# A change to a kernel

A Trainium2 kernel in raw Bass. Each change is traced through the code before it is run; then its result is given, and at the end why.

## The inputs

From the reference program:

~~~python
D_MODEL = 2048
BATCH = 1
SEQ = 1024
DEPTH = 1
DEC_BATCH = 8
DEC_SEQ = 16
PAST_LEN = 512
CHUNK = 64
Q_BLOCK = 128
EPS = 1e-6
D_CONV = D_MODEL // 2
CONV_WIDTH = 3
D_ATTN = D_MODEL - D_CONV
N_HEADS = 8
HEAD_DIM = D_ATTN // (2 * N_HEADS)
V_DIM = 2 * HEAD_DIM
D_PROJ = 3 * D_CONV + 3 * D_ATTN
SPLITS = (D_CONV, 2 * D_CONV, 3 * D_CONV, 3 * D_CONV + D_ATTN, 3 * D_CONV + 2 * D_ATTN)
N_GROUPS = 4
EXPERTS_PER_GROUP = 8
N_EXPERTS = N_GROUPS * EXPERTS_PER_GROUP
TOP_K = 2
D_EXPERT = 512
kernel_name = "hymba_conv_diffattn_hiermoe_stream_step"
_drawn_inputs = setup_inputs
def setup_inputs(seed: int = 0) -> dict:
    key = jax.random.key(seed)
    ks = jax.random.split(key, 24)
    nrm = lambda k, s, sc: jax.random.normal(k, s, jnp.float32) * sc
    L = DEPTH
    return {
        "x_prompt": nrm(ks[0], (BATCH, SEQ, D_MODEL), 1.0),
        "x_sample": nrm(ks[1], (DEC_BATCH, DEC_SEQ, D_MODEL), 1.0),
        "cache_k": nrm(ks[2], (L, DEC_BATCH, PAST_LEN, N_HEADS, 2, HEAD_DIM), 1.0),
        "cache_v": nrm(ks[3], (L, DEC_BATCH, PAST_LEN, N_HEADS, V_DIM), 1.0),
        "state_conv": nrm(ks[4], (L, DEC_BATCH, CONV_WIDTH - 1, D_CONV), 1.0),
        "norm_mix": 1.0 + nrm(ks[5], (L, D_MODEL), 0.02),
        "w_in": nrm(ks[6], (L, D_MODEL, D_PROJ), D_MODEL ** -0.5),
        "conv_w": nrm(ks[7], (L, CONV_WIDTH, D_CONV), CONV_WIDTH ** -0.5),
        "lambda_q1": nrm(ks[8], (L, HEAD_DIM), 0.1),
        "lambda_k1": nrm(ks[9], (L, HEAD_DIM), 0.1),
        "lambda_q2": nrm(ks[10], (L, HEAD_DIM), 0.1),
        "lambda_k2": nrm(ks[11], (L, HEAD_DIM), 0.1),
        "head_norm": 1.0 + nrm(ks[12], (L, V_DIM), 0.02),
        "w_out": nrm(ks[13], (L, D_MODEL, D_MODEL), D_MODEL ** -0.5),
        "norm_ffn": 1.0 + nrm(ks[14], (L, D_MODEL), 0.02),
        "w_router_group": nrm(ks[15], (L, D_MODEL, N_GROUPS), D_MODEL ** -0.5),
        "b_router_group": nrm(ks[16], (L, N_GROUPS), 0.01),
        "w_router_expert": nrm(ks[17], (L, D_MODEL, N_EXPERTS), D_MODEL ** -0.5),
        "b_router_expert": nrm(ks[18], (L, N_EXPERTS), 0.01),
        "w_expert_in": nrm(ks[19], (L, N_EXPERTS, D_MODEL, 2 * D_EXPERT), D_MODEL ** -0.5),
        "w_expert_out": nrm(ks[20], (L, N_EXPERTS, D_EXPERT, D_MODEL), D_EXPERT ** -0.5),
        "norm_final": 1.0 + nrm(ks[21], (D_MODEL,), 0.02),
    }
def setup_inputs(seed=0):
    import zlib
    import numpy as np
    out = dict(_drawn_inputs(seed))
    spreads = {}
    factors = {'lambda_k1': 6.625,
     'lambda_q2': 6.894,
     'head_norm': 9.5,
     'b_router_group': 15.372,
     'b_router_expert': 14.56,
     'norm_final': 7.59,
     'norm_ffn': 3.838}
    for name, (base, spread) in spreads.items():
        noise = np.random.default_rng([zlib.crc32(name.encode()), seed]).standard_normal(out[name].shape)
        drawn = base * np.exp(spread * noise) if base else spread * noise
        out[name] = __import__('jax').numpy.asarray(drawn.astype(out[name].dtype))
    for name, factor in factors.items():
        out[name] = (out[name] * factor).astype(out[name].dtype)
    return out
~~~

## The kernel

This version passes the check below. Parts that the changes do not touch are left out, as marked.

~~~python
from contextlib import ExitStack
import numpy as np
import concourse.bass as bass
from concourse import mybir
F32 = mybir.dt.float32
F32R = mybir.dt.float32r
I32 = mybir.dt.int32
U32 = mybir.dt.uint32
ALU = mybir.AluOpType
ACT = mybir.ActivationFunctionType
AX = mybir.AxisListType
ds = bass.ds
P = 128
D = 2048
PROMPT = 1024
STREAMS = 8
NEW = 16
PAST = 512
TOK = PROMPT + STREAMS * NEW
NT = TOK // P
KT = D // P
HALF = KT // 2
NB = 3
BLK = TOK // NB
DC = D // 2
CH = DC // P
HEADS = 8
DH = 64
VD = 128
SCALE = DH ** -0.5
LAM_INIT = 0.8 - 0.6
EPS = 1e-6
MASKED = -1e30
GROUPS = 4
PER = 8
EXPERTS = GROUPS * PER
# ... lines 37 to 43 left out
class Ctx:
    def __init__(self, nc, io):
        self.nc, self.io, self.in_use = nc, io, []
        self.passed = nc.alloc_semaphore("passed")
    def sem(self, name):
        self.in_use.append(self.nc.alloc_semaphore(name))
        return self.in_use[-1]
# ... lines 51 to 54 left out
    def start_at_one(self, eng, *sems):
        for sem in sems:
            eng.sem_inc(sem, 1)
    def hold(self, eng):
        eng.sem_inc(self.passed, 1)
    def sems(self, name, n):
        return [self.sem(f"{name}{i}") for i in range(n)]
def phase_norm(c, hT_hi, hT_lo):
    nc, io, sem = c.nc, c.io, c.sem
    SL = 3
    with ExitStack() as mem:
        x = mem.enter_context(nc.sbuf_tensor("n_x", [P, SL, D], F32))
        g = mem.enter_context(nc.sbuf_tensor("n_g", [P, D], F32))
        ssq = mem.enter_context(nc.sbuf_tensor("n_ssq", [P, SL], F32))
        rstd = mem.enter_context(nc.sbuf_tensor("n_rstd", [P, SL], F32))
        small = mem.enter_context(nc.sbuf_tensor("n_small", [19, DC], F32))
        junk = mem.enter_context(nc.psum_tensor("n_junk", [P, D], F32))
        tp = mem.enter_context(nc.psum_tensor("n_tp", [P, 4, 512], F32))
        x_loaded = c.sems("n_x_loaded", SL)
        x_done = c.sems("n_x_done", SL)
        g_loaded, squared, ms_done = sem("n_g_loaded"), sem("n_squared"), sem("n_ms_done")
        small_loaded, small_turned, small_kept = sem("n_small_loaded"), sem("n_small_turned"), sem("n_small_kept")
        rstd_done, h_ready, turned = sem("n_rstd_done"), sem("n_h_ready"), sem("n_turned")
        hi_done, lo_done, ident0, ident_ready = sem("n_hi_done"), sem("n_lo_done"), sem("n_ident0"), sem("n_ident_ready")
        lam_loaded, lam_step = sem("n_lam_loaded"), sem("n_lam_step")
        lam_exp = sem("n_lam_exp")
        lamb = mem.enter_context(nc.sbuf_tensor("n_lamb", [P, 4, DH], F32))
        lw = mem.enter_context(nc.sbuf_tensor("n_lw", [P, 8], F32))
        with nc.Block() as block:
            @block.sync
            def _(sp):
                sp.dma_start(g[:], io.norm_mix.to_broadcast([P, D])).then_inc(g_loaded, 16)
                with sp.Fori(0, NT // SL) as i:
                    for s in range(SL):
                        sp.wait_ge(x_done[s], i + 1)
# ... lines 90 to 96 stand in the diff
                pool.wait_ge(ident0, 1)
                pool.affine_select(out=c.ident[:], in_=c.ident[:], compare_op=ALU.not_equal, fill=1.0, base=0,
                                   pattern=[[-1, P]], channel_multiplier=1).then_inc(ident_ready, 1)
                pool.memset(c.eps[:], EPS).then_inc(ident_ready, 1)
            @block.scalar
            def _(act):
                def root(s, t):
                    act.activation(junk[:], x[:, s, :], ACT.Square, accum_out=ssq[:, s:s + 1]).then_inc(squared, 1)
                    act.wait_ge(squared, t + 1)
                    act.activation(ssq[:, s:s + 1], ssq[:, s:s + 1], ACT.Sqrt, bias=c.eps[:], scale=1.0 / D).then_inc(ms_done, 1)
                act.wait_ge(ident_ready, 2)
                act.wait_ge(x_loaded[0], 16)
                root(0, 0)
                def keep_hi(t, n):
                    for q in range(4):
                        act.wait_ge(turned, 4 * n + q + 1)
                        act.activation(hT_hi[:, 4 * q:4 * q + 4, ds(t * P, P)],
                                       tp[:, q, :].rearrange("p (a b) -> p a b", a=4), ACT.Copy).then_inc(hi_done, 1)
                with act.Fori(0, NT // SL - 1) as i:
# ... lines 116 to 131 left out
            def _(dve):
                dve.wait_ge(g_loaded, 16)
                with dve.Fori(0, NT // SL) as i:
                    for s in range(SL):
                        t = i * SL + s
                        dve.wait_ge(ms_done, t + 1)
                        dve.reciprocal(rstd[:, s:s + 1], ssq[:, s:s + 1]).then_inc(rstd_done, 1)
                        dve.wait_ge(rstd_done, t + 1)
                        dve.scalar_tensor_tensor(x[:, s, :], x[:, s, :], rstd[:, s:s + 1], g[:], ALU.mult,
                                                 ALU.mult).then_inc(h_ready, 1)
                        for q in range(4):
                            dve.wait_ge(hi_done, 4 * t + q + 1)
                            dve.tensor_tensor(hT_lo[:, 4 * q:4 * q + 4, ds(t * P, P)],
                                              tp[:, q, :].rearrange("p (a b) -> p a b", a=4),
                                              hT_hi[:, 4 * q:4 * q + 4, ds(t * P, P)], ALU.subtract).then_inc(lo_done, 1)
                dve.wait_ge(small_turned, 1)
                dve.tensor_copy(c.taps[:], tp[:, 0, 0:CH * 19].rearrange("p (a b) -> p a b", a=CH)).then_inc(small_kept, 1)
                dve.wait_ge(lam_loaded, 32)
                lv = lamb[:].rearrange("p (m a) d -> p m a d", m=2)
                dve.tensor_tensor(lv[:, :, 0, :], lv[:, :, 0, :], lv[:, :, 1, :], ALU.mult).then_inc(lam_step, 1)
                dve.wait_ge(lam_step, 1)
# ... lines 153 to 162 stand in the diff
                pe.wait_ge(ident_ready, 1)
                with pe.Fori(0, NT // SL) as i:
                    for s in range(SL):
                        t = i * SL + s
                        pe.wait_ge(h_ready, t + 1)
                        for q in range(4):
                            pe.wait_ge(lo_done, 4 * t + 1)
                            for j in range(4):
                                k = 4 * q + j
                                mm = pe.transpose(tp[:, q, j * P:(j + 1) * P], x[:, s, k * P:(k + 1) * P], c.ident[:])
                            mm.then_inc(turned, 1)
                        pe.wait_ge(turned, 4 * t + 4)
                        pe.sem_inc(x_done[s], 1)
                pe.wait_ge(small_loaded, 16)
                pe.wait_ge(lo_done, 4 * NT + 1)
                for j in range(CH):
                    mm = pe.transpose(tp[:, 0, j * 19:(j + 1) * 19], small[:, j * P:(j + 1) * P], c.ident[0:19, 0:19])
                mm.then_inc(small_turned, 1)
def weight_chunks(c, tag, w_raw, w_hi, w_lo):
# ... lines 182 to 189 left out
    def split_chunk(pool, n):
        for half in range(2):
            part = slice(half * HALF, (half + 1) * HALF)
# ... lines 193 to 216 left out
def phase_project(c, hT_hi, hT_lo):
    nc, io, sem = c.nc, c.io, c.sem
    NCONV = 3 * CH
    with ExitStack() as mem:
        def sb(name, shape, dt=F32):
            return mem.enter_context(nc.sbuf_tensor(name, shape, dt))
# ... lines 223 to 235 left out
        zeroed, step = sem("p_zeroed"), sem("p_conv_step")
# ... lines 237 to 243 left out
        with nc.Block() as block:
            @block.sync
            def _(sp):
                with sp.Fori(0, CH) as t:
                    for r, kind in enumerate((2, 1, 0)):
                        load(sp, t * 3 + r, lambda half: w[half, :, :, ds(t * P + kind * DC, P)])
                with sp.Fori(0, 3 * CH) as t:
                    load(sp, t + NCONV, lambda half: w[half, :, :, ds(t * P + 3 * DC, P)])
            @block.gpsimd
            def _(pool):
                pool.memset(up[:, 0:2], 0.0).then_inc(zeroed, 1)
                with pool.Fori(0, N) as n:
                    split_chunk(pool, n)
            @block.tensor
            def _(pe):
# ... lines 259 to 365 left out
            def _(act):
# ... lines 367 to 381 left out
                act.wait_ge(rows_stored, 16 * 2 * CH + 1)
                act.wait_ge(e_stored, 16 * 3 * CH + 1)
def head_norm(c, dve, o, square, ssq, rstd, step, n, root_ready):
    dve.wait_ge(root_ready, n + 1)
    dve.reciprocal(rstd[:], ssq[:]).then_inc(step, 1)
    dve.wait_ge(step, 4 * n + 3)
    dve.tensor_tensor(o[:], o[:], rstd[:].unsqueeze(2).to_broadcast([P, HEADS, VD]), ALU.mult).then_inc(step, 1)
    dve.wait_ge(step, 4 * n + 4)
def norm_sums(c, dve, o, square, ssq, step, n):
    dve.tensor_tensor(square[:], o[:], o[:], ALU.mult).then_inc(step, 1)
    dve.wait_ge(step, 4 * n + 1)
    dve.tensor_reduce(ssq[:], square[:], AX.X, ALU.add).then_inc(step, 1)
def phase_attend(c, a_hi, a_lo, o_hi, o_lo):
    nc, io, sem = c.nc, c.io, c.sem
    QT = PROMPT // P
    with ExitStack() as mem:
        def sb(name, shape, dt=F32):
            return mem.enter_context(nc.sbuf_tensor(name, shape, dt))
# ... lines 400 to 434 stand in the diff
                    pool.wait_ge(split_lo, t + 1)
                    pool.dma_start(a_raw[:], io.chunks[ds(t, 1), :, :].rearrange("a p n -> (a p) n")).then_inc(raw_loaded, 16)
                    pool.wait_ge(raw_loaded, 16 * (t + 1))
                    hi = a_hi[:, ds(t, 1), :].rearrange("p a b -> p (a b)")
# ... lines 439 to 549 stand in the diff
    KEYS = PAST + NEW
    PT = PAST // P
    with ExitStack() as mem:
        def sb(name, shape, dt=F32):
            return mem.enter_context(nc.sbuf_tensor(name, shape, dt))
        k = sb("d_k", [P, PT, DC])
        v = sb("d_v", [P, PT, DC])
        vn = sb("d_vn", [NEW, DC])
        kT = sb("d_kT", [P, HEADS, KEYS])
        qs = sb("d_q", [P, HEADS, P])
        qx = sb("d_qx", [P, HG, P])
        pr = sb("d_pr", [P, KEYS])
        mixer, mixl = sb("d_mixer", [P, HG * NEW]), sb("d_mixl", [P, HG * NEW])
        at = sb("d_at", [P, PT + 1, HG * NEW])
        orow = sb("d_orow", [NEW, DC])
        mx, nb, l, rl = (sb(f"d_{n}", [P, 1]) for n in ("mx", "nb", "l", "rl"))
        ssq, rstd = sb("d_ssq", [P, HEADS]), sb("d_rstd", [P, HEADS])
        o = k[:, 0, :].rearrange("p (a b) -> p a b", a=HEADS)
        square = k[:, 1, :].rearrange("p (a b) -> p a b", a=HEADS)
        t_ps = mem.enter_context(nc.psum_tensor("d_t", [P, 2, 512], F32))
        s_ps = mem.enter_context(nc.psum_tensor("d_s", [P, 1024], F32))
        at_ps = mem.enter_context(nc.psum_tensor("d_at_ps", [P, 512], F32))
        o_ps = mem.enter_context(nc.psum_tensor("d_o_ps", [P, 512], F32))
# ... lines 573 to 575 left out
        scores_done, step, exp_done, mixl_ready = sem("d_scores_done"), sem("d_step"), sem("d_exp_done"), sem("d_mixl_ready")
        at_done, at_kept, o_done, o_kept, o_stored = sem("d_at_done"), sem("d_at_kept"), sem("d_o_done"), sem("d_o_kept"), sem("d_o_stored")
        bias_ready = sem("d_bias_ready")
        o_loaded, nstep, root_ready, normed = sem("d_o_loaded"), sem("d_nstep"), sem("d_root_ready"), sem("d_normed")
        o_turned, hi_kept, lo_kept = sem("d_o_turned"), sem("d_hi_kept"), sem("d_lo_kept")
        G = HEADS // HG
        with nc.Block() as block:
            @block.sync
            def _(sp):
# ... lines 585 to 597 left out
            def _(pool):
                pool.memset(qx[:], 0.0).then_inc(qx_zeroed, 1)
            @block.tensor
            def _(pe):
# ... lines 602 to 646 left out
            def _(dve):
# ... lines 648 to 656 left out
                def spread_queries(b, hg, n):
                    dve.wait_ge(scores_done, n + 1)
                    for j in range(HG):
                        for m in range(2):
                            part = slice(m * DH, (m + 1) * DH)
# ... lines 662 to 664 left out
                with dve.Fori(0, STREAMS) as b:
                    spread_queries(b, 0, b * G)
                    for h in range(1, HEADS, 2):
                        dve.wait_ge(k_turned, b * HEADS + h + 2)
                        if h == 1:
                            dve.wait_ge(scores_done, b * G + 1)
                        dve.tensor_copy(kT[:, h, 0:PAST], t_ps[:, 1, :]).then_inc(kT_ready[1], 1)
                    for hg in range(G):
                        n = b * G + hg
                        dve.wait_ge(scores_done, n + 2)
                        dve.tensor_reduce(mx[:], s_ps[:, 0:KEYS], AX.X, ALU.max).then_inc(step, 1)
                        dve.wait_ge(step, 2 * n + 1)
                        dve.tensor_scalar(nb[:], mx[:], -SCALE, None, ALU.mult).then_inc(bias_ready, 1)
                        if hg == 0:
                            spread_queries(b, 1, n + 1)
                        dve.wait_ge(exp_done, n + 2)
                        dve.reciprocal(rl[:], l[:]).then_inc(step, 1)
                        dve.wait_ge(step, 2 * n + 2)
                        dve.tensor_scalar(mixl[:], mixer[:], rl[:], None, ALU.mult).then_inc(mixl_ready, 1)
                        dve.wait_ge(at_done, n + 2)
                        w = PT * HG * NEW
                        dve.tensor_copy(at[:, 0:PT, :].rearrange("p a b -> p (a b)"), at_ps[:, 0:w])
                        dve.tensor_copy(at[0:NEW, PT, :], at_ps[0:NEW, w:w + HG * NEW]).then_inc(at_kept, 1)
# ... lines 688 to 694 stand in the diff
                dve.wait_ge(lo_kept, 1)
            @block.scalar
            def _(act):
                with act.Fori(0, STREAMS) as b:
                    for h in range(0, HEADS, 2):
                        act.wait_ge(k_turned, b * HEADS + h + 2)
                        if h == 0:
                            act.wait_ge(scores_done, b * G + 1)
                        act.activation(kT[:, h, 0:PAST], t_ps[:, 0, :], ACT.Copy).then_inc(kT_ready[0], 1)
                    for hg in range(G):
                        n = b * G + hg
                        act.wait_ge(bias_ready, n + 1)
                        act.wait_ge(at_done, n + 1)
                        act.activation(pr[:], s_ps[:, 0:KEYS], ACT.Exp, bias=nb[:], scale=SCALE, accum_out=l[:]).then_inc(exp_done, 1)
# ... lines 709 to 711 left out
                        act.activation(orow[:, hg * 512:(hg + 1) * 512], o_ps[0:NEW, :], ACT.Copy).then_inc(o_kept, 1)
# ... lines 713 to 718 left out
def phase_mix_out(c, a_hi, a_lo, o_hi, o_lo):
    nc, io, sem = c.nc, c.io, c.sem
    with ExitStack() as mem:
        def sb(name, shape, dt=F32):
            return mem.enter_context(nc.sbuf_tensor(name, shape, dt))
# ... lines 724 to 737 left out
        with nc.Block() as block:
            @block.sync
            def _(sp):
                with sp.Fori(0, KT) as n:
                    load(sp, n, lambda half: w[half, :, :, ds(n * P, P)])
            @block.gpsimd
            def _(pool):
                with pool.Fori(0, KT) as n:
                    split_chunk(pool, n)
            @block.tensor
            def _(pe):
# ... lines 749 to 765 left out
            def _(dve):
# ... lines 767 to 772 left out
                def add_rows(m):
                    dve.wait_ge(x_loaded, 16 * (m + 1))
                    dve.wait_ge(rows_stored, 16 * m + 1)
                    for b in range(NB):
                        dve.wait_ge(e_turned, NB * m + b + 1)
                        add = dve.tensor_tensor(rows[:, b * NB:(b + 1) * NB, :],
# ... lines 779 to 787 left out
            def _(act):
                with act.Fori(0, KT) as n:
                    act.wait_ge(rows_ready, n + 1)
                    act.dma_start(x[:], x_cols[:, :, ds(n * P, P)]).then_inc(x_loaded, 16)
                    act.wait_ge(rows_ready, n + 2)
                    act.dma_start(x1_cols[:, :, ds(n * P, P)], rows[:]).then_inc(rows_stored, 16)
                act.wait_ge(rows_stored, 16 * KT + 1)
def phase_route(c):
    nc, io, sem = c.nc, c.io, c.sem
    SL = 3
    NP = TOPK * NT
    with ExitStack() as mem:
        def sb(name, shape, dt=F32):
            return mem.enter_context(nc.sbuf_tensor(name, shape, dt))
# ... lines 802 to 806 left out
        ssq, rstd = sb("r_ssq", [P, SL]), sb("r_rstd", [P, SL])
# ... lines 808 to 825 left out
        cum_ps = mem.enter_context(nc.psum_tensor("r_cum", [P, 2, 512], F32))
        x_loaded, x_turned, h_stored = c.sems("r_x_loaded", SL), c.sems("r_x_turned", SL), c.sems("r_h_stored", SL)
        params, squared, root_done, rstd_done = sem("r_params"), sem("r_squared"), sem("r_root_done"), sem("r_rstd_done")
        h_ready, turned, kept_a, kept_v = sem("r_h_ready"), sem("r_turned"), sem("r_kept_a"), sem("r_kept_v")
        logits_done, logits_kept = sem("r_logits_done"), sem("r_logits_kept")
        consts, step, gaps_ready, exps_done = sem("r_consts"), sem("r_step"), sem("r_gaps_ready"), sem("r_exps_done")
# ... lines 832 to 835 left out
            def _(sp):
                sp.dma_start(g[:], io.norm_ffn.to_broadcast([P, D])).then_inc(params, 16)
                sp.dma_start(wr[:], io.w_router.rearrange("(k p) n -> p k n", p=P)).then_inc(params, 16)
                sp.dma_start(br[:], io.b_router.to_broadcast([P, NR])).then_inc(params, 16)
                with sp.Fori(0, NT // SL) as i:
                    for s in range(SL):
                        sp.wait_ge(x_turned[s], i + 1)
                        c.hold(sp)
                        sp.wait_ge(h_stored[s], 16 * i + 1)
                        c.hold(sp)
                        sp.dma_start(x[:, s, :], io.x1[ds((i * SL + s) * P, P), :]).then_inc(x_loaded[s], 16)
# ... lines 847 to 871 left out
                def root(s, t):
                    act.activation(junk[:], x[:, s, :], ACT.Square, accum_out=ssq[:, s:s + 1]).then_inc(squared, 1)
                    act.wait_ge(squared, t + 1)
                    act.activation(ssq[:, s:s + 1], ssq[:, s:s + 1], ACT.Sqrt, bias=c.eps[:], scale=1.0 / D).then_inc(root_done, 1)
# ... lines 876 to 999 left out
def phase_experts(c):
    nc, io, sem = c.nc, c.io, c.sem
# ... lines 1002 to 1005 left out
    with ExitStack() as mem:
        def sb(name, shape, dt=F32):
            return mem.enter_context(nc.sbuf_tensor(name, shape, dt))
# ... lines 1009 to 1020 left out
        t_ps = mem.enter_context(nc.psum_tensor("e_t", [P, 2, 512], F32))
# ... lines 1022 to 1026 left out
        x_loaded, turned, t_hi, t_kept = sem("e_x_loaded"), sem("e_turned"), sem("e_t_hi"), c.sems("e_t_kept", 2)
# ... lines 1028 to 1038 left out
        with nc.Block() as block:
# ... lines 1040 to 1053 left out
                def body(t):
                    ex = sp.value_load(c.tile_expert[0:1, ds(t, 1)], min_val=0, max_val=EXPERTS - 1)
                    for u in range(AHEAD, UN):
                        load(t, ex, u)
                    nx = sp.value_load(c.tile_expert[0:1, ds(t + 1, 1)], min_val=0, max_val=EXPERTS - 1)
                    for u in range(AHEAD):
                        load(t + 1, nx, u)
                tiles(sp, body)
            @block.gpsimd
            def _(pool):
                def gather(t):
                    pool.wait_ge(idx_ready, t + 1)
                    c.hold(pool)
                    pool.indirect_dma_start(out=x[:], out_offset=None, in_=io.h2, in_offset=bass.IndirectOffsetOnAxis(
                        ap=gather_idx[:].bitcast(U32), axis=0)).then_inc(x_loaded, 16)
                gather(0)
                def body(t):
                    pool.wait_ge(turned, 5 * t + 4)
                    gather(t + 1)
                    pool.wait_ge(row_idx_ready, t + 1)
                    pool.wait_ge(y_kept_a, 2 * t + 2 + 1)
                    pool.wait_ge(y_kept_v, 2 * t + 2 + 1)
                    c.hold(pool)
                    pool.indirect_dma_start(out=io.expert_rows, out_offset=bass.IndirectOffsetOnAxis(ap=row_idx[:].bitcast(U32), axis=0),
                                            in_=y[:], in_offset=None, bounds_check=TOPK * TOK - 1, oob_is_err=False).then_inc(y_stored, 16)
                    pool.wait_ge(y_stored, 16 * t + 16)
                    pool.sem_inc(y_free, 1)
                count = tiles(pool, body)
                pool.wait_ge(y_stored, count * 16)
                pool.wait_ge(x_loaded, count * 16 + 16)
# ... lines 1084 to 1170 left out
            def _(dve):
# ... lines 1172 to 1187 left out
                def body(t):
# ... lines 1189 to 1209 left out
def phase_final(c):
    nc, io, sem = c.nc, c.io, c.sem
    SL = 3
    with ExitStack() as mem:
        def sb(name, shape, dt=F32):
            return mem.enter_context(nc.sbuf_tensor(name, shape, dt))
        x, r0, r1 = (sb(f"f_{n}", [P, SL, D]) for n in ("x", "r0", "r1"))
        g, junk = sb("f_g", [P, D]), sb("f_junk", [P, D])
        ssq, rstd = sb("f_ssq", [P, SL]), sb("f_rstd", [P, SL])
        loaded, stored = c.sems("f_loaded", SL), c.sems("f_stored", SL)
        g_loaded, step, summed = sem("f_g_loaded"), sem("f_step"), sem("f_summed")
        squared, root_done, rstd_done, ready = sem("f_squared"), sem("f_root_done"), sem("f_rstd_done"), sem("f_ready")
        with nc.Block() as block:
            @block.sync
            def _(sp):
                sp.dma_start(g[:], io.norm_final.to_broadcast([P, D])).then_inc(g_loaded, 16)
                with sp.Fori(0, NT // SL) as i:
                    for s in range(SL):
                        t = i * SL + s
                        sp.wait_ge(stored[s], 16 * i + 1)
                        sp.dma_start(x[:, s, :], io.x1[ds(t * P, P), :]).then_inc(loaded[s], 16)
                        sp.dma_start(r0[:, s, :], io.expert_rows[ds(t * P, P), :]).then_inc(loaded[s], 16)
                        sp.dma_start(r1[:, s, :], io.expert_rows[ds(t * P + TOK, P), :]).then_inc(loaded[s], 16)
            @block.vector
            def _(dve):
                def add(s, i, t):
# ... lines 1236 to 1239 left out
                def scale(s, t):
# ... lines 1241 to 1257 left out
            def _(act):
# ... lines 1259 to 1270 left out
class Dram:
    def __init__(self, x, cache_k, cache_v, small, norm_mix, w_in, lam, head_norm, w_out, norm_ffn, w_router, b_router,
                 w_ei, w_eo, norm_final, y_all, k_all, v_all, conv_all):
        self.x, self.cache_k, self.cache_v, self.small = x, cache_k, cache_v, small
        self.norm_mix, self.w_in, self.lam, self.head_norm, self.w_out = norm_mix, w_in, lam, head_norm, w_out
        self.norm_ffn, self.w_router, self.b_router, self.w_ei, self.w_eo = norm_ffn, w_router, b_router, w_ei, w_eo
        self.norm_final, self.y_all, self.k_all, self.v_all, self.conv_all = norm_final, y_all, k_all, v_all, conv_all
def build(nc, io):
    io.chunks = nc.dram_tensor("chunks", (3 * CH, P, TOK), F32).ap()
    io.o_new = nc.dram_tensor("o_new", (STREAMS * NEW, DC), F32).ap()
    io.x1 = nc.dram_tensor("x1", (TOK, D), F32).ap()
    io.h2 = nc.dram_tensor("h2", (TOK, D), F32).ap()
    io.slots = nc.dram_tensor("slots", ((MAXT + 1) * P, 4), I32).ap()
    io.expert_rows = nc.dram_tensor("expert_rows", (TOPK * TOK, D), F32).ap()
    with ExitStack() as stack:
        c = Ctx(nc, io)
        def sb(name, shape, dt=F32):
            return stack.enter_context(nc.sbuf_tensor(name, shape, dt))
        c.ident = sb("ident", [P, P])
# ... lines 1290 to 1296 stand in the diff
            hT_hi = mem.enter_context(nc.sbuf_tensor("hT_hi", [P, KT, TOK], F32R))
            hT_lo = mem.enter_context(nc.sbuf_tensor("hT_lo", [P, KT, TOK], F32R))
            phase_norm(c, hT_hi, hT_lo)
            phase_project(c, hT_hi, hT_lo)
        with ExitStack() as mem:
            def cat(name):
                return mem.enter_context(nc.sbuf_tensor(name, [P, CH, TOK], F32R))
            o_hi, o_lo = cat("o_hi"), cat("o_lo")
            phase_decode(c, o_hi, o_lo)
            a_hi, a_lo = cat("a_hi"), cat("a_lo")
            phase_attend(c, a_hi, a_lo, o_hi, o_lo)
            phase_mix_out(c, a_hi, a_lo, o_hi, o_lo)
# ... lines 1309 to 1312 left out
def kernel(x_prompt, x_sample, cache_k, cache_v, state_conv, norm_mix, w_in, conv_w, lambda_q1, lambda_k1, lambda_q2,
           lambda_k2, head_norm, w_out, norm_ffn, w_router_group, b_router_group, w_router_expert, b_router_expert,
# ... lines 1315 to 1318 left out
    arrays = dict(
# ... lines 1320 to 1326 left out
        head_norm=a(head_norm).reshape(1, VD),
# ... lines 1328 to 1353 left out
~~~

## The check

Each version is built for the chip and then run in the instruction-level simulator with its race detector on. The run must end, and the outputs must be finite and agree with the reference within bounds. A version can fail by a data race, a semaphore race, a deadlock, NaN or inf, wrong values, a read of memory that it has not written, or a refusal by the build. The simulator fills memory that was never written with NaN and refuses most reads of bytes that still belong to an earlier tile. The race detector takes semaphore waits and drains, with what follows from them, as order. Queue order serves between TensorE's matmuls and transposes, except in the row-tile case below; on another engine it does not order a compute instruction's write after an earlier compute instruction's read, whatever the distance. It also counts as data races, when nothing orders them, two engines on one PSUM bank and 32-partition quadrant, reads included; two matmuls from different row tiles of one tiling mode into one bank and quadrant; and two Pool instructions in which different Q7 cores both read or both write the same 16 partitions, the cores being counted from each operand's start partition. A wait on an engine's compute instruction covers its earlier compute instructions. Most reads of SBUF or PSUM bytes last written under another tensor's name are refused, padding included.

## Change 1, to the kernel above

~~~diff
--- before.py
+++ after.py
@@ -90,7 +90,7 @@
                         sp.dma_start(x[:, s, :], io.x[ds((i * SL + s) * P, P), :]).then_inc(x_loaded[s], 16)
                 sp.dma_start(small[:], io.small).then_inc(small_loaded, 16)
                 sp.dma_start(lamb[:].rearrange("p a b -> p (a b)"), io.lam.to_broadcast([P, 4 * DH])).then_inc(lam_loaded, 16)
-                sp.dma_start(c.hn[:, 0:VD], io.head_norm.to_broadcast([P, VD])).then_inc(lam_loaded, 16)
+                sp.dma_start(c.hn[:], io.head_norm.to_broadcast([P, VD])).then_inc(lam_loaded, 16)
             @block.gpsimd
             def _(pool):
                 pool.memset(c.ident[:], 0.0).then_inc(ident0, 1)
@@ -153,10 +153,7 @@
                 dve.tensor_reduce(lw[:, 0:2], lv[:, :, 0, :], AX.X, ALU.add).then_inc(lam_step, 1)
                 dve.wait_ge(lam_exp, 1)
                 dve.scalar_tensor_tensor(c.neglam[:], lw[:, 3:4], -LAM_INIT, lw[:, 2:3], ALU.add, ALU.subtract).then_inc(lam_step, 1)
-                dve.tensor_scalar(c.hn[:, 0:VD], c.hn[:, 0:VD], 1.0 - LAM_INIT, None, ALU.mult).then_inc(lam_step, 1)
-                dve.wait_ge(lam_step, 4)
-                for r in range(1, HEADS):
-                    dve.tensor_copy(c.hn[:, r * VD:(r + 1) * VD], c.hn[:, 0:VD]).then_inc(lam_step, 1)
+                dve.tensor_scalar(c.hn[:], c.hn[:], 1.0 - LAM_INIT, None, ALU.mult).then_inc(lam_step, 1)
             @block.tensor
             def _(pe):
                 c.start_at_one(pe, *x_done, lo_done)
@@ -400,35 +397,39 @@
         q = sb("a_q", [P, 2, PROMPT])
         k = sb("a_k", [P, 2, PROMPT])
         v = sb("a_v", [P, 2, QT, VD])
-        pr = sb("a_pr", [P, 2, PROMPT])
-        at = sb("a_at", [P, PROMPT])
-        o = sb("a_o", [P, QT, VD])
-        square = sb("a_square", [P, QT, VD])
-        mx, nb, l, rl, cf = (sb(f"a_{n}", [P, 2]) for n in ("mx", "nb", "l", "rl", "cf"))
+        pr = sb("a_pr", [P, 2, 2, PROMPT])
+        at = sb("a_at", [P, 2, PROMPT])
+        o = sb("a_o", [P, 2, QT, VD])
+        nb, l, rl = (sb(f"a_{n}", [P, 2, 2]) for n in ("nb", "l", "rl"))
+        mx, cf = sb("a_mx", [P, 2]), sb("a_cf", [P, 1])
         ssq, rstd = sb("a_ssq", [P, QT]), sb("a_rstd", [P, QT])
+        a_raw = sb("a_raw", [P, TOK])
+        square = a_raw[:, 0:QT * VD].rearrange("p (a b) -> p a b", a=QT)
         s_ps = mem.enter_context(nc.psum_tensor("a_s", [P, 2, PROMPT], F32))
-        t_ps = mem.enter_context(nc.psum_tensor("a_t", [P, PROMPT], F32))
+        t_ps = mem.enter_context(nc.psum_tensor("a_t", [P, 2, 512], F32))
         o_ps = mem.enter_context(nc.psum_tensor("a_o_ps", [P, 2, 512], F32))
         head_loaded, head_used = c.sems("a_head_loaded", 2), c.sems("a_head_used", 2)
-        scores_done, exp_done = sem("a_scores_done"), sem("a_exp_done")
-        step, bias_ready, mixed = sem("a_step"), sem("a_bias_ready"), sem("a_mixed")
-        turned, at_ready, pv_done, o_kept = sem("a_turned"), sem("a_at_ready"), sem("a_pv_done"), sem("a_o_kept")
-        nstep, root_ready, normed = sem("a_nstep"), sem("a_root_ready"), sem("a_normed")
-        sums_ready = sem("a_sums_ready")
-        o_turned, hi_kept, lo_kept = sem("a_o_turned"), sem("a_hi_kept"), sem("a_lo_kept")
-        a_raw = sb("a_raw", [P, TOK])
+        scores_done, exp_done, bias_ready = c.sems("a_scores_done", 2), c.sems("a_exp_done", 2), c.sems("a_bias_ready", 2)
+        step, mixed = sem("a_step"), sem("a_mixed")
+        turned, t_kept = c.sems("a_turned", 2), c.sems("a_t_kept", 2)
+        at_ready, pv_done, o_kept = sem("a_at_ready"), sem("a_pv_done"), sem("a_o_kept")
+        sums_ready, root_ready, rstd_ready, scaled, normed = (sem(f"a_{n}") for n in ("sums_ready", "root_ready", "rstd_ready", "scaled", "normed"))
+        squared, out_hi, out_done = sem("a_squared"), sem("a_out_hi"), sem("a_out_done")
         raw_loaded, split_hi, split_lo = sem("a_raw_loaded"), sem("a_split_hi"), sem("a_split_lo")
-        STEPS = 4
+        STEPS = 6
+        TURNS = {7: (0, 1), 0: (2,), 1: (3,), 2: (4,), "out": (5, 6), 3: (7,), 4: (8, 9), 5: (10, 11), 6: (12, 13),
+                 "last out": (2, 3)}
+        OUT_STEP = 3
+        def bank_use(h, turn):
+            missing = 1 if isinstance(h, int) and h == 0 and turn < TURNS["out"][0] else 2
+            return turn % 2, 7 * h + turn // 2 - missing
+        def blocks(i, n):
+            return range(4 * n, min(4 * n + 4, i + 1))
+        def pair(body, eng):
+            body(0, True)
+            with eng.Fori(1, HEADS // 2) as it:
+                body(it, False)
         with nc.Block() as block:
-            @block.sync
-            def _(sp):
-                with sp.Fori(0, HEADS // 2) as it:
-                    for s in range(2):
-                        h = 2 * it + s
-                        sp.wait_ge(head_used[s], it + 1)
-                        sp.dma_start(q[:, s, :], io.chunks[ds(h + CH, 1), :, 0:PROMPT].rearrange("a p n -> (a p) n")).then_inc(head_loaded[s], 16)
-                        sp.dma_start(k[:, s, :], io.chunks[ds(h + 2 * CH, 1), :, 0:PROMPT].rearrange("a p n -> (a p) n")).then_inc(head_loaded[s], 16)
-                        sp.dma_start(v[:, s, :, :], io.v_all[0:PROMPT, ds(h * VD, VD)].rearrange("(t p) e -> p t e", p=P)).then_inc(head_loaded[s], 16)
             @block.gpsimd
             def _(pool):
                 with pool.Fori(0, CH) as t:
@@ -439,111 +440,191 @@
                     pool.tensor_copy(hi, a_raw[:]).then_inc(split_hi, 1)
                     pool.wait_ge(split_hi, t + 1)
                     pool.tensor_tensor(a_lo[:, ds(t, 1), :].rearrange("p a b -> p (a b)"), a_raw[:], hi, ALU.subtract).then_inc(split_lo, 1)
+                pool.wait_ge(split_lo, CH + 1)
+                with pool.Fori(0, HEADS // 2) as it:
+                    for s in range(2):
+                        h = 2 * it + s
+                        pool.wait_ge(o_kept, QT * (h + 1))
+                        pool.tensor_tensor(square, o[:, s], o[:, s], ALU.mult).then_inc(squared, 1)
+                        pool.wait_ge(rstd_ready, h + 1)
+                        pool.tensor_tensor(o[:, s], o[:, s], rstd[:].unsqueeze(2).to_broadcast([P, QT, VD]), ALU.mult).then_inc(scaled, 1)
+                        pool.wait_ge(scaled, h + 1)
+                        pool.tensor_tensor(o[:, s], o[:, s], c.hn[:].unsqueeze(1).to_broadcast([P, QT, VD]), ALU.mult).then_inc(normed, 1)
+            @block.sync
+            def _(sp):
+                with sp.Fori(0, HEADS // 2) as it:
+                    for s in range(2):
+                        h = 2 * it + s
+                        sp.wait_ge(head_used[s], it + 1)
+                        c.hold(sp)
+                        sp.dma_start(q[:, s, :], io.chunks[ds(h + CH, 1), :, 0:PROMPT].rearrange("a p n -> (a p) n")).then_inc(head_loaded[s], 16)
+                        sp.dma_start(k[:, s, :], io.chunks[ds(h + 2 * CH, 1), :, 0:PROMPT].rearrange("a p n -> (a p) n")).then_inc(head_loaded[s], 16)
+                        sp.dma_start(v[:, s, :, :], io.v_all[0:PROMPT, ds(h * VD, VD)].rearrange("(t p) e -> p t e", p=P)).then_inc(head_loaded[s], 16)
             @block.tensor
             def _(pe):
-                c.start_at_one(pe, *head_used, exp_done, at_ready, o_kept, turned, pv_done, split_lo)
+                c.start_at_one(pe, *head_used, *exp_done, *t_kept, split_lo)
                 def scores(s, i, g):
-                    pe.wait_ge(exp_done, 2 * g + 1)
                     for m in range(2):
+                        pe.wait_ge(exp_done[m], g + 1)
                         for b in range(0, P * (i + 1), 512):
                             e = min(b + 512, P * (i + 1))
                             mm = pe.matmul(s_ps[:, m, b:e], q[m * DH:(m + 1) * DH, s, i * P:(i + 1) * P],
                                            k[m * DH:(m + 1) * DH, s, b:e], start=True, stop=True)
-                    mm.then_inc(scores_done, 1)
-                def weigh_values(s, i, g):
+                        mm.then_inc(scores_done[m], 1)
+                def turn(i, h, g):
                     pe.wait_ge(mixed, g + 1)
+                    for n, at_turn in enumerate(TURNS[i]):
+                        bank, before = bank_use(h, at_turn)
+                        pe.wait_ge(t_kept[bank], before + 1)
+                        for j in blocks(i, n):
+                            mm = pe.transpose(t_ps[:, bank, (j % 4) * P:(j % 4 + 1) * P], pr[:, i % 2, 0, j * P:(j + 1) * P],
+                                              c.ident[:])
+                        mm.then_inc(turned[bank], 1)
+                def weigh(s, i, g):
                     pe.wait_ge(at_ready, g + 1)
                     for j in range(i + 1):
-                        mm = pe.transpose(t_ps[:, j * P:(j + 1) * P], pr[:, 0, j * P:(j + 1) * P], c.ident[:])
-                    mm.then_inc(turned, 1)
-                    pe.wait_ge(at_ready, g + 2)
-                    if i % 2 == 0:
-                        pe.wait_ge(o_kept, (g - i % 2 if i else g) + 1)
-                    for j in range(i + 1):
-                        mm = pe.matmul(o_ps[:, i % 2, 0:VD], at[:, j * P:(j + 1) * P], v[:, s, j, :], start=(j == 0), stop=(j == i))
+                        mm = pe.matmul(o_ps[:, i % 2, 0:VD], at[:, i % 2, j * P:(j + 1) * P], v[:, s, j, :], start=(j == 0), stop=(j == i))
                     mm.then_inc(pv_done, 1)
-                with pe.Fori(0, HEADS // 2) as it:
+                def turn_out(h, s, turns=TURNS["out"]):
+                    pe.wait_ge(normed, h)
+                    for n, at_turn in enumerate(turns):
+                        bank, before = bank_use(h, at_turn)
+                        pe.wait_ge(t_kept[bank], before + 1)
+                        for j in range(4):
+                            mm = pe.transpose(t_ps[:, bank, j * P:(j + 1) * P], o[:, s, 4 * n + j, :], c.ident[:])
+                        mm.then_inc(turned[bank], 1)
+                def body(it, first):
                     for s in range(2):
                         h = 2 * it + s
+                        start = first and s == 0
                         pe.wait_ge(head_loaded[s], 48 * (it + 1))
-                        scores(s, 0, h * QT)
                         for i in range(QT):
-                            if i + 1 < QT:
-                                scores(s, i + 1, h * QT + i + 1)
-                            weigh_values(s, i, h * QT + i)
-                        pe.wait_ge(pv_done, (h + 1) * QT + 1)
-                        pe.sem_inc(head_used[s], 1)
-                        pe.wait_ge(normed, h + 1)
-                        for j in range(QT):
-                            mm = pe.transpose(t_ps[:, j * P:(j + 1) * P], o[:, j, :], c.ident[:])
-                        mm.then_inc(o_turned, 1)
-                        pe.wait_ge(lo_kept, h + 1)
+                            g = h * QT + i
+                            scores(s, i, g)
+                            if not (start and i < 2):
+                                weigh(s if i >= 2 else 1 - s, (i - 2) % QT, g - 2)
+                            if i == 1 and not start:
+                                pe.wait_ge(pv_done, g - 1)
+                                pe.sem_inc(head_used[1 - s], 1)
+                            if not (start and i == 0):
+                                turn((i - 1) % QT, h, g - 1)
+                            if i == OUT_STEP and not start:
+                                turn_out(h, 1 - s)
+                pair(body, pe)
+                n = HEADS * QT
+                weigh(1, QT - 2, n - 2)
+                turn(QT - 1, HEADS, n - 1)
+                weigh(1, QT - 1, n - 1)
+                turn_out(HEADS, 1, TURNS["last out"])
             @block.vector
             def _(dve):
-                def soft_bias(i, g):
+                def bias(i, g):
                     w = P * (i + 1)
-                    dve.wait_ge(scores_done, g + 1)
-                    dve.memset(s_ps[0:P // 2, :, w - P // 2:w], MASKED).then_inc(step, 1)
-                    dve.wait_ge(step, STEPS * g + 1)
-                    dve.tensor_reduce(mx[:], s_ps[:, :, 0:w], AX.X, ALU.max).then_inc(step, 1)
-                    dve.wait_ge(step, STEPS * g + 2)
-                    dve.wait_ge(exp_done, 2 * g + 1)
-                    dve.tensor_scalar(nb[:], mx[:], -SCALE, None, ALU.mult).then_inc(bias_ready, 1)
-                def mix(i, g):
-                    w = P * (i + 1)
-                    dve.wait_ge(exp_done, 2 * g + 2 + 1)
-                    dve.reciprocal(rl[:], l[:]).then_inc(step, 1)
-                    dve.wait_ge(step, STEPS * g + 3)
-                    dve.tensor_scalar(cf[:, 0:1], rl[:, 1:2], l[:, 0:1], c.neglam[:], ALU.mult, ALU.mult).then_inc(step, 1)
-                    dve.wait_ge(step, STEPS * g + 4)
-                    dve.scalar_tensor_tensor(pr[:, 0, 0:w], pr[:, 1, 0:w], cf[:, 0:1], pr[:, 0, 0:w], ALU.mult, ALU.add).then_inc(mixed, 1)
-                def keep_o(i, g):
-                    dve.wait_ge(pv_done, g + 2)
-                    dve.tensor_scalar(o[:, i, :], o_ps[:, i % 2, 0:VD], rl[:, 0:1], None, ALU.mult).then_inc(o_kept, 1)
-                with dve.Fori(0, HEADS // 2) as it:
+                    for m in range(2):
+                        dve.wait_ge(scores_done[m], g + 1)
+                        dve.memset(s_ps[0:P // 2, m, w - P // 2:w], MASKED).then_inc(step, 1)
+                        dve.wait_ge(step, STEPS * g + 2 * m + 1)
+                        dve.tensor_reduce(mx[:, m:m + 1], s_ps[:, m, 0:w], AX.X, ALU.max).then_inc(step, 1)
+                        dve.wait_ge(step, STEPS * g + 2 * m + 2)
+                        dve.tensor_scalar(nb[:, i % 2, m:m + 1], mx[:, m:m + 1], -SCALE, None, ALU.mult).then_inc(bias_ready[m], 1)
+                def mix(i, g, kept):
+                    w, s = P * (i + 1), i % 2
+                    if kept:
+                        dve.wait_ge(o_kept, g - 1)
+                    for m in range(2):
+                        dve.wait_ge(exp_done[m], g + 2)
+                    dve.reciprocal(rl[:, s, :], l[:, s, :]).then_inc(step, 1)
+                    dve.wait_ge(step, STEPS * g + 5)
+                    dve.tensor_scalar(cf[:], rl[:, s, 1:2], l[:, s, 0:1], c.neglam[:], ALU.mult, ALU.mult).then_inc(step, 1)
+                    dve.wait_ge(step, STEPS * g + 6)
+                    dve.scalar_tensor_tensor(pr[:, s, 0, 0:w], pr[:, s, 1, 0:w], cf[:], pr[:, s, 0, 0:w], ALU.mult, ALU.add).then_inc(mixed, 1)
+                def keep_o(i, g, s, turned_out=None):
+                    dve.wait_ge(pv_done, g + 1)
+                    if turned_out is not None:
+                        dve.wait_ge(out_done, turned_out)
+                    dve.tensor_scalar(o[:, s, i, :], o_ps[:, i % 2, 0:VD], rl[:, i % 2, 0:1], None, ALU.mult).then_inc(o_kept, 1)
+                def sums(h):
+                    dve.wait_ge(squared, h)
+                    dve.tensor_reduce(ssq[:], square, AX.X, ALU.add).then_inc(sums_ready, 1)
+                def inverse(h):
+                    dve.wait_ge(root_ready, h)
+                    dve.reciprocal(rstd[:], ssq[:]).then_inc(rstd_ready, 1)
+                def out_lo(h, turns=TURNS["out"]):
+                    for n, at_turn in enumerate(turns):
+                        bank, _ = bank_use(0, at_turn)
+                        part = slice(n * 512, (n + 1) * 512)
+                        dve.wait_ge(out_hi, 2 * h - 1 + n)
+                        dve.tensor_tensor(o_lo[:, ds(h - 1, 1), part].rearrange("p a b -> p (a b)"), t_ps[:, bank, :],
+                                          o_hi[:, ds(h - 1, 1), part].rearrange("p a b -> p (a b)"), ALU.subtract).then_inc(t_kept[bank], 1)
+                def body(it, first):
                     for s in range(2):
                         h = 2 * it + s
-                        soft_bias(0, h * QT)
+                        start = first and s == 0
                         for i in range(QT):
                             g = h * QT + i
-                            mix(i, g)
-                            if i + 1 < QT:
-                                soft_bias(i + 1, g + 1)
-                            keep_o(i, g)
-                        dve.wait_ge(o_kept, (h + 1) * QT + 1)
-                        norm_sums(c, dve, o, square, ssq, nstep, h)
-                        head_norm(c, dve, o, square, ssq, rstd, nstep, h, root_ready)
-                        dve.tensor_tensor(o[:].rearrange("p a b -> p (a b)"), o[:].rearrange("p a b -> p (a b)"), c.hn[:],
-                                          ALU.mult).then_inc(normed, 1)
-                        dve.wait_ge(hi_kept, h + 1)
-                        dve.tensor_tensor(o_lo[:, ds(h, 1), 0:PROMPT].rearrange("p a b -> p (a b)"), t_ps[:],
-                                          o_hi[:, ds(h, 1), 0:PROMPT].rearrange("p a b -> p (a b)"),
-                                          ALU.subtract).then_inc(lo_kept, 1)
+                            bias(i, g)
+                            if not (start and i < 2):
+                                keep_o((i - 2) % QT, g - 2, s if i >= 2 else 1 - s, h - 1 if i == 2 and not first else None)
+                            if i == OUT_STEP and not start:
+                                inverse(h)
+                            mix(i, g, not (start and i < 2))
+                            if not start:
+                                if i == 2:
+                                    sums(h)
+                                if i == OUT_STEP + 1:
+                                    out_lo(h)
+                pair(body, dve)
+                n = HEADS * QT
+                keep_o(QT - 2, n - 2, 1)
+                keep_o(QT - 1, n - 1, 1)
+                sums(HEADS)
+                inverse(HEADS)
+                out_lo(HEADS, TURNS["last out"])
             @block.scalar
             def _(act):
                 def exponentials(i, g):
-                    w = P * (i + 1)
-                    act.wait_ge(bias_ready, g + 1)
-                    act.wait_ge(turned, g + 1)
+                    w, s = P * (i + 1), i % 2
                     for m in range(2):
-                        act.activation(pr[:, m, 0:w], s_ps[:, m, 0:w], ACT.Exp, bias=nb[:, m:m + 1], scale=SCALE,
-                                       accum_out=l[:, m:m + 1]).then_inc(exp_done, 1)
-                def keep_at(i, g):
-                    act.wait_ge(turned, g + 2)
-                    act.wait_ge(pv_done, g + 1)
-                    act.activation(at[:, 0:P * (i + 1)], t_ps[:, 0:P * (i + 1)], ACT.Copy).then_inc(at_ready, 1)
-                with act.Fori(0, HEADS // 2) as it:
+                        act.wait_ge(bias_ready[m], g + 1)
+                        act.activation(pr[:, s, m, 0:w], s_ps[:, m, 0:w], ACT.Exp, bias=nb[:, s, m:m + 1], scale=SCALE,
+                                       accum_out=l[:, s, m:m + 1]).then_inc(exp_done[m], 1)
+                def keep_at(i, h):
+                    for n, at_turn in enumerate(TURNS[i]):
+                        bank, before = bank_use(h, at_turn)
+                        act.wait_ge(turned[bank], before + 1)
+                        w = P * len(blocks(i, n))
+                        act.activation(at[:, i % 2, n * 512:n * 512 + w], t_ps[:, bank, 0:w], ACT.Copy).then_inc(t_kept[bank], 1)
+                    act.wait_ge(t_kept[bank], before + 2)
+                    act.sem_inc(at_ready, 1)
+                def root(h):
+                    act.wait_ge(sums_ready, h)
+                    act.activation(ssq[:], ssq[:], ACT.Sqrt, bias=c.eps[:], scale=1.0 / VD).then_inc(root_ready, 1)
+                def keep_out(h, turns=TURNS["out"]):
+                    for n, at_turn in enumerate(turns):
+                        bank, before = bank_use(h, at_turn)
+                        act.wait_ge(turned[bank], before + 1)
+                        act.activation(o_hi[:, ds(h - 1, 1), n * 512:(n + 1) * 512].rearrange("p a b -> p (a b)"),
+                                       t_ps[:, bank, :], ACT.Copy).then_inc(out_hi, 1)
+                    act.wait_ge(out_hi, 2 * h)
+                    act.sem_inc(out_done, 1)
+                def body(it, first):
                     for s in range(2):
                         h = 2 * it + s
+                        start = first and s == 0
                         for i in range(QT):
                             g = h * QT + i
-                            act.wait_ge(o_kept, g + 1)
                             exponentials(i, g)
-                            keep_at(i, g)
-                        act.wait_ge(nstep, 4 * h + 2)
-                        act.activation(ssq[:], ssq[:], ACT.Sqrt, bias=c.eps[:], scale=1.0 / VD).then_inc(root_ready, 1)
-                        act.wait_ge(o_turned, h + 1)
-                        act.activation(o_hi[:, ds(h, 1), 0:PROMPT].rearrange("p a b -> p (a b)"), t_ps[:], ACT.Copy).then_inc(hi_kept, 1)
+                            if not (start and i == 0):
+                                keep_at((i - 1) % QT, h)
+                            if not start:
+                                if i == 2:
+                                    root(h)
+                                if i == OUT_STEP:
+                                    keep_out(h)
+                pair(body, act)
+                keep_at(QT - 1, HEADS)
+                root(HEADS)
+                keep_out(HEADS, TURNS["last out"])
 def phase_decode(c, o_hi, o_lo):
     nc, io, sem = c.nc, c.io, c.sem
     HG = 4
@@ -688,7 +769,7 @@
                 dve.wait_ge(o_loaded, 16)
                 norm_sums(c, dve, o, square, ssq, nstep, 0)
                 head_norm(c, dve, o, square, ssq, rstd, nstep, 0, root_ready)
-                dve.tensor_tensor(k[:, 0, :], k[:, 0, :], c.hn[:], ALU.mult).then_inc(normed, 1)
+                dve.tensor_tensor(o[:], o[:], c.hn[:].unsqueeze(1).to_broadcast([P, HEADS, VD]), ALU.mult).then_inc(normed, 1)
                 dve.wait_ge(hi_kept, 1)
                 dve.tensor_tensor(o_lo[:, :, PROMPT:TOK], s_ps[:].rearrange("p (h n) -> p h n", h=HEADS),
                                   o_hi[:, :, PROMPT:TOK], ALU.subtract).then_inc(lo_kept, 1)
@@ -1290,7 +1371,7 @@
         c.eps = sb("eps", [P, 1])
         c.taps = sb("taps", [P, CH, 2 * STREAMS + 3])
         c.neglam = sb("neglam", [P, 1])
-        c.hn = sb("hn", [P, HEADS * VD])
+        c.hn = sb("hn", [P, VD])
         c.tile_expert = sb("tile_expert", [1, MAXT + 1], I32)
         c.tile_count = sb("tile_count", [1, 1], I32)
         with ExitStack() as mem:
~~~

### Trace

1. Hunk by hunk.
 - Norm sync: `c.hn[:]` receives one head_norm row.
 - Norm vector: the seven copies and `wait_ge(lam_step, 4)` go.
 - Attend setup: `pr`, `at`, `o`, `nb`, `l`, `rl` become two-slot; `square` becomes a view of `a_raw`; `t_ps` is two banks; per-half semaphores; `TURNS`, `bank_use`, `pair` appear.
 - Attend body: Pool takes the squares and head norm; PE, DVE and ACT are re-pipelined with output two rows late; SP gains `c.hold`.
 - Decode: `hn` is broadcast over heads.
 - Build: `hn` shrinks to 128 columns.

2. Norm. Does the scaling of `c.hn` read landed data? `lam_loaded` reaches 32 only with both DMAs complete, and DVE waits 32. The removed wait ordered only the removed copies. Decode reads `c.hn[:].unsqueeze(1)` as [P, 8, 128] after `head_norm` waited step 4, so `o` is settled. Each head gets the same 128 weights as before.

3. Space, in bytes per partition. The four concatenations are 4 x 8 x 1152 x 4 = 147456. q, k, v, at, o are 8192 each (40960), pr 16384, a_raw 4608: 209408. Small tensors: nb, l, rl 48, mx 8, cf 4, ssq and rstd 64, giving 209532. Printed globals: ident 512, eps 4, taps 608, neglam 4, hn 512, tile_count 4, making 211176; tile_expert has MAXT+1 words, MAXT being left out, but about 50 tiles would be near 200 bytes. The Trainium skill gives about 208 KiB usable, 212992. Roughly 1.6 KB remains before padding of small tensors, which is tight but positive. PSUM is 4 + 2 + 2 = 8 banks, exactly full.

4. Do `bank_use` counts match real uses? In head 0 the order is turns 2, 3, 4, 7, 8..13. Turn 2: bank 0, 0+1-1 = 0. Turn 3: bank 1, 0. Turn 4: bank 0, 1. Turn 7: bank 1, 3-2 = 1. Turn 8: bank 0, 4-2 = 2. Turn 13: bank 1, 4. Each bank ends at 5. Head 1: turn 0 gives 7-2 = 5; turn 5 gives 7 (5 plus turns 1, 3); turn 6 gives 8 (5 plus 0, 2, 4). Middle head 4, turn 0: 26 = 5+21. End: `turn(7, HEADS)` gives 54 = 5+49, then "last out" turns 2, 3 give 55. All agree.

5. Can two increments meet one wait on `t_kept`, which ACT and DVE both raise, with PE's starting one? PE waits `before + 1` before each reuse, so each increment on a bank follows the previous one through a PE transpose and `turned`. ACT's `before + 2` in `keep_at` can be met only by its own copy. The same reasoning orders `exp_done` and `split_lo`.

6. Slot reuse on ACT. `exponentials(i)` waits only `bias_ready`; what protects `pr[:, i%2]` and `l`? At the preceding step ACT ran `keep_at(i-2)`, waiting `turned` for that row, whose transposes followed `mixed`; mix's reads of `l` and of half 1 precede it. For `at[:, i%2]`, PE issued `weigh(i-2)` before `turn(i)`, and a wait on the later instruction covers the earlier. At head wrap, row 0 follows row 6, kept at step 7.

7. DVE registers. Steps per row are memset, reduce, memset, reduce, reciprocal, cf: 6g+1 to 6g+6, with each wait matching. Old reads of `mx` are covered by `exp_done` of the previous row. `cf` could be overwritten while the last `scalar_tensor_tensor` reads it; the wait on step 6g+1 covers that instruction. `rl[:, s]` is read by `keep_o(g-2)`, and `wait_ge(o_kept, g - 1)` covers it; the two rows without that wait have no earlier reader. `nb` is covered by mix's `exp_done` wait two rows before.

8. PSUM. `scores` half m waits `exp_done[m]` at g+1, so bank pair m has been read; ACT on half 0 and DVE on half 1 are in different banks. Row tiles 0 and 64 write different halves. Does `weigh(g)` overwrite `o_ps[:, i%2]` under a reader? `at_ready` g+1 follows turn(g), which follows `mixed` g+1, which DVE issues after `keep_o(g-2)`. In output turning, DVE waits `out_hi` 2h-1 and 2h per bank, so ACT has left each bank before DVE reads it.

9. Pool. `square` lies in `a_raw`, last read by the split; `split_lo >= CH + 1` follows the last subtraction (PE's one plus 8). Rewriting `square` for head h waits `o_kept` 8(h+1), raised at step 1 of head h+1, later than `sums(h)` on the DVE queue. In-place scaling after the squaring read is ordered by `rstd_ready`, since the sums followed `squared`. `rstd` rewriting follows `squared` of the next head, hence the earlier scaling. The Trainium skill warns that Pool instructions do not synchronise the Q7 cores, but every Pool operand here starts at partition 0 and `scaled` is waited on. No Pool operand is in PSUM.

10. Reuse of `o[:, s]`. In head h, row 0 is stored at step 2 after `out_done >= h-1`. `keep_out(h-1)`, run in head h-1, handles head h-2 and raises exactly that value once `turned` is seen. For h = 2 the value is 1; heads 0 and 1 use fresh slots.

11. Deadlock, head 1 from step 2. DVE mix(2), then sums(1) on `squared` 1, with `o_kept` 8 raised at step 1. ACT root(1) follows; DVE step 3 does bias(3), `keep_o(1)`, inverse(1); Pool normalises. PE does scores(3), weigh(1), turn(2), turn_out on `normed` 1. ACT does exponentials(3), keep_at(2), keep_out. PE scores(4) and weigh(2) then run; turn(3) waits for out_lo on bank 1, which DVE reaches after mix(4), needing only scores(4), exponentials(4) and weigh(2). No cycle. The tail runs weigh(6), turn(7), weigh(7), sums(8), root, inverse, normed 8, turn_out, with out_hi 15 and 16.

12. Loads: `pv_done` 8h at step 1 frees the other slot; `head_used[0]` becomes 2 in head 1, as SP asks for it = 1. `head_loaded` reaches 48 per trip. Values: mask, exponent, division and the 1/VD root are unchanged.

13. Ending: PE no longer waits for the last DVE write. The passing norm phase also ends on an unwaited DVE increment, so this stays a small doubt along with padding. The riskiest new access is Pool's `square` over `a_raw`, closed by `wait_ge(split_lo, CH + 1)` and `wait_ge(o_kept, QT * (h + 1))`. The forecast is a pass.

Verdict before the run: it passes the check (chance of passing: 84 in 100).

### Result

The version passed the check.

## Why change 1 passed

A near version deadlocked:

~~~text
DeadlockException: Deadlock detected!
simulate(): machine quiescent with 25 timeline(s) still parked — deadlock:
  core 0 I-2905: parked on SemWait { wait: SyncWait { sync_type: semaphore, id: 187, ant_name: Some("a_t_kept1"), wait_mode: sem_ge_imm, wait_value: Some(57), wait_reg: None }, receive_overhead_ns: 29 }
  core 0 I-3970: parked on SemWait { wait: SyncWait { sync_type: semaphore, id: 197, ant_name: Some("a_out_hi"), wait_mode: sem_ge_imm, wait_value: Some(15), wait_reg: None }, receive_overhead_ns: 7 }
[cut]
~~~

From that version to this one:

~~~diff
--- before.py
+++ after.py
@@ -418,5 +418,6 @@
         raw_loaded, split_hi, split_lo = sem("a_raw_loaded"), sem("a_split_hi"), sem("a_split_lo")
         STEPS = 6
-        TURNS = {7: (0, 1), 0: (2,), 1: (3,), 2: (4,), "out": (5, 6), 3: (7,), 4: (8, 9), 5: (10, 11), 6: (12, 13)}
+        TURNS = {7: (0, 1), 0: (2,), 1: (3,), 2: (4,), "out": (5, 6), 3: (7,), 4: (8, 9), 5: (10, 11), 6: (12, 13),
+                 "last out": (2, 3)}
         OUT_STEP = 3
         def bank_use(h, turn):
@@ -485,7 +486,7 @@
                         mm = pe.matmul(o_ps[:, i % 2, 0:VD], at[:, i % 2, j * P:(j + 1) * P], v[:, s, j, :], start=(j == 0), stop=(j == i))
                     mm.then_inc(pv_done, 1)
-                def turn_out(h, s):
+                def turn_out(h, s, turns=TURNS["out"]):
                     pe.wait_ge(normed, h)
-                    for n, at_turn in enumerate(TURNS["out"]):
+                    for n, at_turn in enumerate(turns):
                         bank, before = bank_use(h, at_turn)
                         pe.wait_ge(t_kept[bank], before + 1)
@@ -515,5 +516,5 @@
                 turn(QT - 1, HEADS, n - 1)
                 weigh(1, QT - 1, n - 1)
-                turn_out(HEADS, 1)
+                turn_out(HEADS, 1, TURNS["last out"])
             @block.vector
             def _(dve):
@@ -549,6 +550,6 @@
                     dve.wait_ge(root_ready, h)
                     dve.reciprocal(rstd[:], ssq[:]).then_inc(rstd_ready, 1)
-                def out_lo(h):
-                    for n, at_turn in enumerate(TURNS["out"]):
+                def out_lo(h, turns=TURNS["out"]):
+                    for n, at_turn in enumerate(turns):
                         bank, _ = bank_use(0, at_turn)
                         part = slice(n * 512, (n + 1) * 512)
@@ -579,5 +580,5 @@
                 sums(HEADS)
                 inverse(HEADS)
-                out_lo(HEADS)
+                out_lo(HEADS, TURNS["last out"])
             @block.scalar
             def _(act):
@@ -599,6 +600,6 @@
                     act.wait_ge(sums_ready, h)
                     act.activation(ssq[:], ssq[:], ACT.Sqrt, bias=c.eps[:], scale=1.0 / VD).then_inc(root_ready, 1)
-                def keep_out(h):
-                    for n, at_turn in enumerate(TURNS["out"]):
+                def keep_out(h, turns=TURNS["out"]):
+                    for n, at_turn in enumerate(turns):
                         bank, before = bank_use(h, at_turn)
                         act.wait_ge(turned[bank], before + 1)
@@ -624,5 +625,5 @@
                 keep_at(QT - 1, HEADS)
                 root(HEADS)
-                keep_out(HEADS)
+                keep_out(HEADS, TURNS["last out"])
 def phase_decode(c, o_hi, o_lo):
     nc, io, sem = c.nc, c.io, c.sem
~~~

The likeliest place to break is the end of the attend phase, where the last head's output is turned without rows 0 to 2, whose turns come before "out" in a normal trip. The PE wait is a closed formula, `before + 1` from `bank_use`, so the turn number must match the real number of bank uses.

After `turn(QT - 1, HEADS, n - 1)` each bank of `t_ps` has had 5 + 49 + 1 = 55 uses. With PE's starting one, `t_kept` reads 56.

"last out" is `(2, 3)`. Both turns give 7 * 8 + 1 - 2 = 55, so PE waits for 56 on each bank and proceeds.

The near version used "out" there. Turn 5 is bank 1, with 56 + 2 - 2 = 56 uses, so the wait is 57. The message shows `a_t_kept1` parked on 57, one more than is raised before that transpose. The increment to 57 is that of DVE's `out_lo`, which comes after it. The formula counts turns 1 and 3 of a ninth head as uses, and only the first of them occurs.

`a_out_hi` parked on 15 is likely DVE in `out_lo`: 2 * 8 - 1 + 0. ACT's `keep_out` would raise it only after that transpose.

The rule comes from the code: a wait must not exceed the increments that can come before it.

The trace in hindsight. The forecast was right. Step 4 decided it: it counted 54 uses before `turn(7, HEADS)` and 55 before "last out", which is the count that the near version got wrong by one on bank 1.



Step 3 guessed "about 50 tiles", since MAXT is left out; the completed build settles that the buffers fit. Step 13 left the end of the phase open; the pass settles that for the checker, not for the chip.

To carry over. When a software-pipelined loop computes semaphore waits from a per-trip schedule, recount the uses of each bank in the tail after the loop. Where a tail skips part of a trip, the turns after the skipped ones need their own turn numbers or a corrected count.
